# A change to a kernel

A Trainium2 kernel in raw Bass. Each change is traced through the code before it is run; then its result is given, and at the end why.

## The inputs

From the reference program:

~~~python
D_MODEL = 1024
BATCH = 1
SEQ = 256
DEPTH = 2
DEC_BATCH = 8
DEC_SEQ = 4
PAST_LEN = 1024
PAGE_SIZE = 128
HEAD_DIM = 64
ROT_DIM = HEAD_DIM // 4
ROPE_THETA = 500000.0
NORM_EPS = 1e-6
SCALE = HEAD_DIM ** -0.5
NEG_INF = -1e30
TINY = 1e-30
FORCE = 1e9
DIL_PATTERNS = ((128, 1), (512, 4), (2048, 16))
N_DIL = len(DIL_PATTERNS)
A_HEADS = 8
A_KV = 2
A_REP = A_HEADS // A_KV
A_WIDTH = A_HEADS * HEAD_DIM
A_QBLOCK = 128
B_WIDTH = D_MODEL // 2
CONV_W = 3
C_HEADS = 8
C_KV = 2
C_REP = C_HEADS // C_KV
C_WIDTH = C_HEADS * HEAD_DIM
CMP_LEN = 32
CMP_STRIDE = 16
CMP_HIDDEN = 2 * HEAD_DIM
SLC_BLOCK = 64
SLC_TOP = 16
WIN_C = 512
BAND = 128
C_QBLOCK = 64
N_NSA_ROWS = 4
N_BRANCH = 3
IN_NAMES = tuple(n for n, _ in IN_SPLITS)
IN_OFFSETS = tuple(int(v) for v in np.cumsum([w for _, w in IN_SPLITS])[:-1])
N_IN = sum(w for _, w in IN_SPLITS)
kernel_name = 'hybrid_dilated_conv_nsa_decoder_step'
~~~

The reference program's inputs, by name, type and shape:

~~~text
x_prompt: float32 [1, 256, 1024]
x_sample: float32 [8, 4, 1024]
cache_dil1_kv: float32 [2, 8, 128, 2, 2, 64]
cache_dil4_kv: float32 [2, 8, 512, 2, 2, 64]
cache_dil16_kv: float32 [2, 8, 1024, 2, 2, 64]
cache_win_kv: float32 [2, 8, 512, 2, 2, 64]
state_conv: float32 [2, 8, 2, 512]
cache_nsa_kv: float32 [2, 80, 128, 4, 2, 64]
page_table: int32 [8, 8]
norm_g: float32 [2, 1024]
w_in: float32 [2, 1024, 9752]
conv_w: float32 [2, 3, 512]
cmp_pe_k: float32 [2, 32, 64]
cmp_pe_v: float32 [2, 32, 64]
cmp_wk1: float32 [2, 2048, 128]
cmp_wk2: float32 [2, 128, 64]
cmp_wv1: float32 [2, 2048, 128]
cmp_wv2: float32 [2, 128, 64]
w_up_a: float32 [2, 512, 1024]
w_up_b: float32 [2, 512, 1024]
w_up_c: float32 [2, 512, 1024]
w_out: float32 [2, 1024, 1024]
final_norm_g: float32 [1024]
~~~

## The kernel

This version passes the check below. Parts that the changes do not touch are left out, as marked.

~~~python
import concourse.bass as bass
from concourse import mybir
import collections
import numpy as np
FP32 = mybir.dt.float32
BF16 = mybir.dt.bfloat16
I32 = mybir.dt.int32
R32 = mybir.dt.float32r
ALU = mybir.AluOpType
ACT = mybir.ActivationFunctionType
AX = mybir.AxisListType
P = 128
D_MODEL = 1024
KT = D_MODEL // P
DEPTH = 2
SEQ = 256
REQ = 8
NEW = 4
NS = REQ * NEW
T = SEQ + NS
# ... lines 21 to 27 left out
HD = 64
HALF_ROT = 8
THETA = 500000.0
KV = 2
REP = 4
# ... lines 33 to 37 left out
WT = WIDTH // P
CMP_LEN, CMP_STRIDE, SLC = 32, 16, 64
NCP = (SEQ - CMP_LEN) // CMP_STRIDE + 1
NROW = (SEQ // 2 + 16) // 8
POS_ROW = SEQ // 2 // 8
# ... lines 43 to 48 left out
RB = REQ // HB
# ... lines 50 to 52 left out
KEYED = ("d1", "d4", "d16", "win", "slc")
NK = len(KEYED)
VW = NK * P
VCOL = {n: P * i for i, n in enumerate(KEYED)}
A_TYPES = ("d1", "d4", "d16")
FILLS_BANK = (("A", 0, REP - 1), ("A", 1, REP - 1), ("C", 1, REP - 1))
TILES = [("k", t) for t in KEYED] + [("cmp", 0), ("cmp", 1)] + [("q", t, r) for t in range(4) for r in range(REP)] + \
# ... lines 60 to 68 stand in the diff
S_SNEW = S_WNEW + NS
S_SLC = S_SNEW + NS
S_CMP = S_SLC + PAST
S_ALL = S_CMP + 64
MASK_COLS = dict(a=3 * 256, c=256, cmp0=256, cmp1=256, sd4=D4, smix0=MIX, smix1=MIX, swin=WIN,
                 smisc0=P, smisc1=P)
def mask_at():
    at, out = 0, {}
# ... lines 77 to 81 left out
    layer = 0
def of_layer(key, layer):
    return (Now.layer if layer is None else layer, key)
class Signal:
    def __init__(self, nc, name, keys, by=1):
        self.sem, self.by, self.name = nc.alloc_semaphore(name), by, name
# ... lines 88 to 90 left out
    def inc(self, key, layer=None):
        self.raised += 1
        assert self.place[of_layer(key, layer)] == self.raised, (self.name, key)
        return self.sem, self.by
    def at(self, key, layer=None):
        return self.sem, self.by * self.place[of_layer(key, layer)]
class Ring:
    def __init__(self, nc, name, keys, n, by=1, parts=lambda key: 1, free=True, first=0, given=(), restart=False,
# ... lines 99 to 101 left out
        self.full = [nc.alloc_semaphore(f"{name}{b}_full") for b in range(n)]
        self.free = [nc.alloc_semaphore(f"{name}{b}_free") for b in range(n)] if free else None
        self.released = set()
        self.slot, self.nth, self.fills, self.last = {}, {}, {}, {}
# ... lines 106 to 114 left out
    def buf(self, key, layer=None):
        return self.slot[of_layer(key, layer)]
    def fill(self, key, layer=None):
        return self.full[self.buf(key, layer)], self.by
    def is_full(self, key, layer=None):
        return self.full[self.buf(key, layer)], self.by * self.fills[of_layer(key, layer)]
# ... lines 121 to 127 left out
    def is_used(self, key, layer=None):
# ... lines 129 to 134 left out
def prompt_units():
    return [(br, qt, r) for br in "AC" for qt in range(2) for r in range(REP)]
FEATS = [("za", kt) for kt in range(WT)] + [("zc", kt) for kt in range(WT)] + \
        [(kind, kt) for kt in range(WT) for kind in ("h", "c", "b", "zb")]
def unit_types(u):
    br, qt, _ = u
    if br == "C":
        return [("slc", "win")]
    return [A_TYPES] if qt == 0 else [A_TYPES[0:2], A_TYPES[2:3]]
def unit_chunks(u):
    return [(t, kb) for types in unit_types(u) for t in types for kb in range(u[1] + 1)]
# ... lines 146 to 151 left out
def steps(layer):
    out = []
    def splits(item, *quarters):
        return [(kind, item, q) for q in quarters for kind in ("round", "split")]
    def of_tile(kind, n):
        return (kind, ("tok", n // 4) if n < len(TILES) else ("feat", 0), n % 4)
    def tile_splits(*places):
# ... lines 159 to 184 stand in the diff
    units, feats, late = prompt_units(), list(FEATS), []
    def next_feat():
        n = len(FEATS) - len(feats)
        step = [("feat",) + feats.pop(0)]
        return step + (splits(("feat", (n + 2) // 4), (n + 2) % 4) if n + 2 < len(FEATS) else []) + \
# ... lines 190 to 194 left out
    for i, u in enumerate(units):
        out.append(("score", u, 0))
        if i == 0:
            out.append(("gct",))
        if len(unit_types(u)) == 2:
            out += next_feat() + tail(i - 2) + [("score", u, 1)] + late
        else:
            out += (tail(i - 2) if u[0] == "C" else []) + [("exp", u)] + next_feat() + \
                (tail(i - 2) if u[0] == "A" else []) + late + [("scale", u)]
        late = []
        if i >= 2:
            out.append(("pv", units[i - 2]))
            if units[i - 2][0] == "A" and units[i - 2][2] == REP - 1:
# ... lines 208 to 248 left out
    for j, (fh, i) in enumerate(items):
        if j == 0:
            continue
# ... lines 252 to 261 left out
            if ahead < 6:
                out += splits(("up",) + items[ahead], q2)
    return [(layer, s) for s in out]
def start(layer, i):
    return [(layer, ("start", i))] + [(layer, ("square", i))] * (layer > 0)
# ... lines 267 to 274 stand in the diff
            out += [(layer, ("down", i // 4, i % 4))] + start(layer + 1, i)[::-1 if layer + 1 == DEPTH else 1]
            if 2 <= i < 6:
                out += [(layer, (kind, ("down", 1), i - 2)) for kind in ("round", "split")]
            elif i == 6 and layer + 1 < DEPTH:
                out += halves(layer + 1, 0) + halves(layer + 1, 1)
            elif i == 7 and layer + 1 < DEPTH:
                out.append((layer + 1, ("round", ("tok", 0), 2)))
    return out + [(DEPTH, ("root",)), (DEPTH, ("spread",))] + [(DEPTH, ("y", i)) for i in range(KT // 2)]
def trunk_program(nc, a, o):
    ALL = program_steps()
    STEPS = [s for layer, s in ALL if layer == 0]
# ... lines 286 to 289 left out
    of = lambda *kinds: [s for s in STEPS if s[0] in kinds]
# ... lines 291 to 293 left out
    def sb(name, shape, dt=FP32):
        place[name] = row_end[0]
        n = int(np.prod(shape[1:])) * (2 if dt == BF16 else 4)
        row_end[0] += -(-n // 32) * 32
        return nc.alloc_sbuf_tensor_at(name, shape, dt, offset=SBUF_BASE + place[name])
    def rounded(name, shape, tail="_r"):
# ... lines 300 to 338 left out
    w_gc = sb("w_gc", [P, KT, 32])
    gct = sb("gct", [P, 3, 24])
    oT = [sb(f"oT_{m}", [P, WT, T]) for m in "abc"]
    raw_q = [oT[0], oT[2], oT[1], oT[0]]
    raw_v = oT[2]
    qTA = long[:, 0:3 * REP * SEQ].rearrange("p (t r n) -> p t r n", t=3, r=REP)
    w1 = long[:, :].rearrange("p (k l n) -> p k l n", k=2, l=16)
    mT = long[:, 0:KT * T].rearrange("p (k n) -> p k n", k=KT)
    qTC = sb("qTC", [P, REP, SEQ])
    kT = sb("kT", [P, NK, SEQ])
    ktf = kT[:, :, :].rearrange("p t n -> p (t n)")
    kcr, kct = ktf[:, 0:256], ktf[:, 256:512]
    kTn = sb("kTn", [P, NK, NS])
# ... lines 352 to 359 left out
    PT = sb("PT", [P, 2, 768])
    swapped = PT[:, :, :].rearrange("p s n -> p (s n)")[:, 0:REP * T].rearrange("p (r n) -> p r n", r=REP)
# ... lines 362 to 386 left out
    ustart = sb("ustart", [P, WT, REQ, 2])
    conv_w = sb("conv_w", [P, WT, 3])
    tanh = sb("tanh", [P, 4, T])
    prod = sb("prod", [P, T])
    raw_k = [oT[1][:, 0:4, :], prod[:, :].unsqueeze(1)]
    w2 = sb("w2", [P, 2, HD])
    pe_c = sb("pe_c", [P, 2, 16])
# ... lines 394 to 397 left out
    def col(at, n=1):
# ... lines 399 to 417 left out
    for layer, s in ALL:
# ... lines 419 to 454 left out
    BIG = Ring(nc, "big", layered(big_keys), 3, by=16, free=False, first=2, given=[(0, ("tok", 0))], restart=True)
# ... lines 456 to 466 left out
    plain = big
# ... lines 468 to 494 left out
    def high_used_by(layer, k):
        for keys in (gate_keys, up_keys, split_keys):
            if k in keys and keys.index(k) >= 2:
                return layer, keys[keys.index(k) - 2]
# ... lines 499 to 501 left out
    page_keys = [("cmp", which, hb) for hb in range(HB) for which in range(2)] + \
        [("slc", 0, 1), ("slc", 0, 0), ("slc", 1, 0), ("slc", 1, 1)]
    PAGE_PLACES = [paged[0], paged[1], big[0], long]
    PAGE_SLOTS = {("cmp", 0, 0): 1, ("cmp", 1, 0): 0, ("cmp", 0, 1): 1, ("cmp", 1, 1): 0, ("slc", 0, 1): 2,
                  ("slc", 0, 0): 1, ("slc", 1, 0): 0, ("slc", 1, 1): 3}
# ... lines 507 to 509 left out
    PG = [Ring(nc, f"pages_{who}", layered(page_keys), 4, by=16, parts=lambda key, z=z: len(page_share(key, z)),
               free=False, slots=PAGE_SLOTS.get)
          for z, who in enumerate(("pool", "sp"))]
    def pgb(key):
        return PAGE_PLACES[PAGE_SLOTS[key]][:, :].rearrange("p (b g n) -> p b g n", b=RB, g=PAGES)
    sig = lambda name, keys, by=1: Signal(nc, name, layered(keys), by)
    layer_in = sig("layer_in", ["all"], 16 * 5)
    w1_in = sig("w1_in", ["all"], 16)
    x_rounded = Signal(nc, "x_rounded", all_of("start"))
    x_split = Signal(nc, "x_split", [z for z in all_of("start") if z[0] < DEPTH])
    squared = Signal(nc, "squared", all_of("square"))
# ... lines 521 to 527 stand in the diff
    o_split = sig("outputs_split", list(range(3)))
    ROPED = [s[1:] for s in of("rope")]
    roped = sig("roped", ROPED)
    paired = sig("raw_rows_paired", ["all"])
    tanh_done = sig("tanh_done", [s for s in of("feat") if s[1][0] == "z"])
    u_state = sig("conv_state_ready", ["all"])
    maxed = sig("max_ready", UNITS)
    expd = sig("probs_ready", UNITS)
    weighed = sig("weights_ready", [u for u in UNITS if u[0] == "C"])
    a_scaled = sig("mixer_a_probs_scaled", [u for u in UNITS if u[0] == "A"])
    c_scaled = sig("mixer_c_probs_scaled", [u for u in UNITS if u[0] == "C"])
    cmp_scaled = sig("cmp_probs_scaled", [0, 1])
    HIDDEN = [s for s in of("ghidt", "hid") if s[0] == "ghidt" or s[3:] == (0, 1)]
    hid_tanh = sig("hidden_tanh", HIDDEN)
    hid_done = sig("hidden_ready", HIDDEN)
    zeroed = sig("blocks_zeroed", ["all"])
    kc_done = sig("kc_roped", ["p", 0, 1])
    cexpd = sig("cmp_probs_ready", [0, 1])
    smaxed = sig("row_max_ready", [s[1:] for s in of("sexp")])
    sexpd = sig("row_probs_ready", [s[1:] for s in of("sexp")])
    cnormed = sig("cmp_probs_normed", [0, 1])
    so_done = sig("rows_out_ready", of("soA", "soC"))
    b_ready = sig("mixer_b_ready", list(range(WT)))
    o_rounded = sig("outputs_rounded", list(range(3)))
# ... lines 552 to 556 left out
    x_in = [nc.alloc_semaphore(f"x{i}_in") for i in range(KT // 2)]
    first_in = [nc.alloc_semaphore(f"first_weights{q}_in") for q in range(4)]
# ... lines 559 to 566 left out
        before = tanhs[i - 4]
# ... lines 568 to 577 left out
        before = PTR.before(key)
        return pt_used(*before) if before else (None, 0)
    def big_used(layer, key):
        kind = key[0]
# ... lines 582 to 593 left out
        kind, which, hb = key
# ... lines 595 to 618 left out
    def load_pages(queue, key, z, numbers, requests=range(RB)):
        kind, which, hb = key
        if key in page_keys[0:2]:
            queue.wait_ge(*big_used(Now.layer, split_keys[page_keys.index(key) - 2]))
        elif key == ("slc", 0, 1):
            queue.wait_ge(*big_used(Now.layer, ("kA", 1)))
        elif key == ("slc", 1, 1):
# ... lines 626 to 628 left out
        for i in page_share(key, z):
            b, g = divmod(i, PAGES)
            if b in requests:
                src = a["pool"][Now.layer, bass.ds(numbers[hb][i], 1), :, which + 2 * (kind == "slc"), :]
                queue.dma_start(pgb(key)[:, b, g, :], src.rearrange("a p n -> (a p) n")).then_inc(*PG[z].fill(key))
    with nc.Block() as block:
        @block.sync
        def _(sp):
            Now.layer = 0
            def load_x(i):
                sp.dma_start(x[:, 2 * i:2 * i + 2, :], a["x"][:, 2 * i:2 * i + 2, :]).then_inc(x_in[i], 16)
            def load_first(q):
                sp.dma_start(split_part(bigb(("tok", 0)), ("tok", 0), q), split_part(a["w_tok"][0, 0], ("tok", 0), q))\
                    .then_inc(first_in[q], 16)
# ... lines 643 to 649 stand in the diff
                load_first(q)
            for dst, src in CONSTS:
                sp.dma_start(dst, src).then_inc(const_in, 16)
            for layer in LAYERS:
                Now.layer = layer
                n_copies = 0
                copies = [(n, b) for n in ("dil1", "dil4", "dil16", "win") for b in range(REQ)]
                def copy_cache(name, b):
                    old, new = a["cache_" + name], o["kept_" + name]
                    n = old.shape[2]
                    src = old[layer, b, NEW:n, :].rearrange("n c -> (n c)").rearrange("(s e) -> s e", s=16)
                    dst = new[layer, b, 0:n - NEW, :].rearrange("n c -> (n c)").rearrange("(s e) -> s e", s=16)
                    sp.dma_start(dst, src).then_inc(copied, 16)
                for key in loads:
                    if (layer, key) == (0, ("feat", 0)):
                        numbers = page_numbers(sp, 1)
                    if key == ("vA", 0):
                        load_pages(sp, ("cmp", 0, 0), 1, numbers)
                    elif key == ("kA", 1):
                        load_pages(sp, ("cmp", 1, 0), 1, numbers)
                    elif key == ("vA", 1):
                        load_pages(sp, ("cmp", 0, 1), 1, numbers)
                    elif key == ("win", 1):
                        load_pages(sp, ("cmp", 1, 1), 1, numbers)
                    elif key == ("gate", 0, 0):
                        load_pages(sp, ("slc", 0, 1), 1, numbers)
                        load_pages(sp, ("slc", 0, 0), 1, numbers)
                        load_pages(sp, ("slc", 1, 1), 1, numbers, (0, 1))
                        sp.wait_ge(*pages_used(layer, ("slc", 0, 0)))
                    elif key == ("up", 0, 0):
                        load_pages(sp, ("slc", 1, 0), 1, numbers)
                        load_pages(sp, ("slc", 1, 1), 1, numbers, (2, 3))
                    elif key == ("gate", 0, 2):
# ... lines 683 to 695 stand in the diff
                    elif kind == "feat":
                        dst, src = buf[:, :], a["w_feat"][layer, key[1]]
                    elif kind == "kA":
                        dst, src = buf[:, 0:RB * 896], a["k_a"][layer, key[1]]
                    elif kind == "vA":
                        dst, src = buf[:, 0:RB * 896], a["v_a"][layer, key[1]]
                    elif kind == "win":
                        dst, src = buf[:, :], a["kv_win"][layer, key[1]]
                    elif kind == "gate":
                        dst, src = buf[:, :], a["w_gate"][layer, key[1], key[2]]
                    elif kind == "up":
                        dst, src = buf, a["w_up"][layer, key[1], key[2]]
# ... lines 708 to 713 stand in the diff
                    if n_copies < len(copies) and key not in (("tok", 0), ("tok", 1)):
                        for _ in range(3 if kind == "feat" else 2):
                            if n_copies < len(copies):
                                copy_cache(*copies[n_copies])
                                n_copies += 1
                assert n_copies == len(copies)
            for i in range(KT // 2):
                sp.wait_ge(y_ready, i + 1)
                sp.dma_start(o["y"][:, 2 * i:2 * i + 2, :], xnT[:, 2 * i:2 * i + 2, :]).then_inc(y_out, 16)
            sp.wait_ge(copied, 16 * DEPTH * len(copies))
# ... lines 724 to 730 stand in the diff
            def store(dst, src, done=stored_new):
                pool.dma_start(dst, src).then_inc(done, 16)
                return 1
            n_stores, n_new = 0, 0
# ... lines 735 to 742 stand in the diff
                    pool.wait_ge(*PJ.is_used(("proj", TILES.index(("cmp", 1)))))
                    n_stores += store(o["raw_rows"][layer], raw_cmp, stored)
                elif s == ("vturn", 0):
                    for j in (3, 0):
                        pool.wait_ge(*TR.is_used(("vturn", j)))
                    n_stores += store(o["values_prompt"][layer], v_prompt, stored)
                    n_new += store(o["values_new"][layer], v_new)
                elif k == "scale" and s[1][0] == "C":
                    u = s[1]
                    slot = UNITS.index(u) % 2
# ... lines 753 to 775 left out
        def _(pe):
            mm = nc.tensor.matmul
            def precise(out, lhs, rhs, n, weights, quarter, ready=None):
                pe.wait_ge(*split_done.at(("split", weights, quarter)))
# ... lines 780 to 795 left out
            for layer, s in ALL:
                Now.layer = layer
                k = s[0]
                if k == "root":
                    pe.wait_ge(set_up, 4)
                    wait(pe, TR.is_free(s))
                    if layer < DEPTH:
                        pe.wait_ge(*summed.at(("square", KT - 1)))
                        mm(tr(s)[:, 0:T], ones[:, :], total[:, 0:T], start=True, stop=True).then_inc(*TR.fill(s))
                        continue
                    pe.wait_ge(*summed.at(("square", KT - 2)))
                    for n, part in enumerate((total, squared_x[(KT - 1) % 2])):
                        if n:
                            pe.wait_ge(*squared.at(("square", KT - 1)))
# ... lines 810 to 813 left out
                elif k == "rnt":
                    pe.wait_ge(*inverted.at(("root",)))
# ... lines 816 to 818 left out
                elif k == "spread":
                    pe.wait_ge(*inverted.at(("root",)))
# ... lines 821 to 832 left out
                elif k == "gc":
                    wait(pe, PJ.is_free(s))
                    pe.wait_ge(*layer_in.at("all"))
# ... lines 836 to 862 left out
                elif k == "feat":
                    i = FEATS.index(s[1:])
# ... lines 865 to 867 left out
                    wh, wl = parts_of(item, q4)
                    precise(pj(s)[:, 0:T], lambda c: (wh[:, c, :], wl[:, c, :]),
                            lambda c: (xnT_high[:, c, :], xnT_low[:, c, :]), KT, item, q4).then_inc(*PJ.fill(s))
                elif k == "score":
                    _, u, j = s
# ... lines 873 to 879 stand in the diff
                        for g in range(KV):
                            rows = slice(HD * g, HD * (g + 1))
                            q = qTA[rows, A_TYPES.index(t), r, P * qt:P * (qt + 1)] if br == "A" else \
                                qTC[rows, r, P * qt:P * (qt + 1)]
                            last = mm(sc(s + (g,))[:, i * nk:(i + 1) * nk], q, kT[rows, KEYED.index(t), 0:nk],
# ... lines 885 to 887 left out
                elif k == "pturn":
                    u = s[1]
                    slot = UNITS.index(u) % 2
                    pe.wait_ge(*(a_scaled if u[0] == "A" else c_scaled).at(u))
# ... lines 892 to 895 left out
                elif k == "pv":
                    u = s[1]
                    br, qt, r = u
                    okey = ("o", br, qt)
# ... lines 900 to 945 left out
                elif k == "cscore":
                    qt = s[1]
                    wait(pe, SC.is_free(s))
                    pe.wait_ge(*kc_done.at("p"))
# ... lines 950 to 1003 left out
                elif k == "sscore":
                    _, hb, what = s
                    wait(pe, SC.is_free(s))
                    if what in ("d4", "mix"):
                        pe.wait_ge(*BIG.is_full(("kA", hb)))
                        keys = bigb(("kA", hb))[:, 0:RB * 896].rearrange("p (b n) -> p b n", b=RB)
                    elif what == "win":
                        pe.wait_ge(*BIG.is_full(("win", hb)))
# ... lines 1012 to 1019 left out
                    def add(out, qs, ks):
# ... lines 1021 to 1040 left out
                    elif what == "cmp":
                        pe.wait_ge(*kc_done.at(hb))
# ... lines 1043 to 1047 left out
                    else:
                        z = int(what[-1])
                        for pg in PG:
                            pe.wait_ge(*pg.is_full(("slc", 0, hb)))
# ... lines 1052 to 1070 left out
                elif k == "sturn":
                    _, hb, what = s
                    branch, parts = SROWS[what]
                    for br in branch:
                        pe.wait_ge(*sexpd.at((hb, br)))
# ... lines 1076 to 1080 left out
                elif k == "spv":
# ... lines 1082 to 1087 left out
                    if what in ("d4", "mix"):
                        pe.wait_ge(*BIG.is_full(("vA", hb)))
# ... lines 1090 to 1116 left out
                    else:
                        z = int(what[-1])
                        for pg in PG:
                            pe.wait_ge(*pg.is_full(("slc", 1, hb)))
# ... lines 1121 to 1154 left out
        def _(act):
# ... lines 1156 to 1158 left out
            for layer, s in ALL:
                Now.layer = layer
                k = s[0]
                if k == "start":
# ... lines 1163 to 1165 left out
                    if layer == 0:
                        if i == 0:
                            act.wait_ge(g_in, 16)
                        act.wait_ge(x_in[i // 2], 16)
# ... lines 1170 to 1173 left out
                elif k == "square":
# ... lines 1175 to 1177 left out
                    if i >= 2:
                        act.wait_ge(*summed.at(("square", max(i - 2, 1))))
                    f(squared_x[i % 2][:, 0:T], x[:, i, :], ACT.Square).then_inc(*squared.inc(s))
                elif k == "root":
                    act.wait_ge(*TR.is_full(s))
                    dst, src = (rnB, tr(s)[:, 0:T]) if layer < DEPTH else (rn, tr(s)[:, 0:3])
                    f(dst, src, ACT.Sqrt, bias=eps, scale=1.0 / D_MODEL).then_inc(*TR.release(s))
                elif k == "rnt":
# ... lines 1186 to 1193 stand in the diff
                    act.wait_ge(*PJ.is_full(s))
                    kind = TILES[i][0]
                    if TILES[i] in RAW_AFTER:
                        act.wait_ge(*roped.at(RAW_AFTER[TILES[i]]))
                    dst = raw_q[TILES[i][1]][:, TILES[i][2], :] if kind == "q" else raw_k[i // K_SLC][:, i % K_SLC, :] \
                        if kind == "k" else prod[:, :] if i == V_SLC else raw_v[:, i - V_FIRST, :]
                    f(dst, pj(s)[:, 0:T], ACT.Copy, scale=SCALE if kind == "q" else 1.0).then_inc(*PJ.release(s))
                elif k == "vturn":
                    act.wait_ge(*TR.is_full(s))
                    j = s[1]
                    if j == 0:
                        slc = slice(VCOL["slc"], VCOL["slc"] + P)
                        for tt, n in enumerate(PARTS):
                            last = f(v_prompt[:, tt, slc] if tt < 2 else v_new[:, slc], tr(s)[0:n, P * tt:P * (tt + 1)],
# ... lines 1208 to 1212 left out
                elif k == "round":
                    item, q = s[1:]
                    if (layer, item) == (0, ("tok", 0)):
                        act.wait_ge(first_in[q], 16)
# ... lines 1217 to 1254 left out
                elif k == "exp":
                    u = s[1]
                    slot = UNITS.index(u) % 2
                    br, qt, r = u
# ... lines 1259 to 1269 left out
                elif k == "pturn":
                    u = s[1]
                    if u != UNITS[0]:
                        act.wait_ge(*unit_used(UNITS[UNITS.index(u) - 1]))
# ... lines 1274 to 1344 left out
        def _(dve):
# ... lines 1346 to 1356 left out
            def split(high, low, full):
# ... lines 1358 to 1360 left out
            def turn_pairs(part, turned):
                n = part.shape[1]
                cos, sin = (rot_n[:, z, :].unsqueeze(1).to_broadcast([P, n, T]) for z in range(2))
                link(v.stream_shuffle(turned, part, SWAP))
                v.tensor_tensor(turned, turned, sin, ALU.mult)
                link(v.tensor_tensor(part, part, cos, ALU.mult))
                return part, turned
# ... lines 1368 to 1372 left out
            for layer, s in ALL:
# ... lines 1374 to 1381 left out
                elif k == "square":
# ... lines 1383 to 1391 left out
                    else:
                        dve.wait_ge(*summed.at(("square", i - 1)))
                        v.tensor_tensor(total[:, 0:T], total[:, 0:T], squared_x[i % 2][:, 0:T], ALU.add)\
                            .then_inc(*summed.inc(s))
                elif k == "root":
                    dve.wait_ge(*TR.is_used(s))
                    if layer < DEPTH:
                        v.reciprocal(rnB, rnB).then_inc(*inverted.inc(s))
                        dve.wait_ge(*inverted.at(s))
                        continue
# ... lines 1402 to 1406 left out
                elif k == "rots":
# ... lines 1408 to 1411 left out
                elif k == "proj" and TILES[s[1]][0] == "cmp":
                    dve.wait_ge(*PJ.is_full(s))
                    v.tensor_tensor(raw_cmp[:, TILES[s[1]][1], :], pj(s)[:, 0:T], rnB, ALU.mult).then_inc(*PJ.release(s))
                elif k == "norm":
                    i = s[1]
                    v.scalar_tensor_tensor(xnT[:, i, :], x[:, i, :], gT[:, layer, i:i + 1], rnB, ALU.mult, ALU.mult)\
# ... lines 1418 to 1424 stand in the diff
                    two = slice(2 * s[1], 2 * s[1] + 2)
                    dve.wait_ge(*TR.is_full(("spread",)))
                    v.tensor_tensor(xnT[:, two, :], xg[:, two, :],
                                    tr(("spread",))[:, 0:T].unsqueeze(1).to_broadcast([P, 2, T]), ALU.mult)\
                        .then_inc(y_ready, 1)
                elif k == "split":
                    item, q = s[1:]
                    h_part, l_part, full = high_part(item, q), *(split_part(z, item, q) for z in (low(item), bigb(item)))
                    dve.wait_ge(*high_done.at(("round", item, q)))
                    v.tensor_tensor(l_part, full, h_part.bitcast(FP32), ALU.subtract).then_inc(*split_done.inc(s))
                elif k == "gct":
                    dve.wait_ge(*TR.is_used(s))
                    link(v.tensor_scalar(gct[:, 0:2, :], gct[:, 0:2, :], 1.0, 0.5, ALU.add, ALU.mult))
                elif k == "osplit":
                    i = s[1]
                    dve.wait_ge(*o_rounded.at(i))
# ... lines 1441 to 1467 stand in the diff
                        dve.wait_ge(*PJ.is_used(("proj", TILES.index(("cmp", kind)))))
                    dve.wait_ge(*layer_in.at("all"))
                    for kv in range(KV):
                        last = v.tensor_copy(cT[:, :, kv, P:P + 16], pe_c[:, :, :])
                        for par in range(2):
                            pairs = raw_cmp[HD * kv:HD * (kv + 1), :, 0:SEQ].rearrange("p k (n z) -> p k n z", z=2)
                            last = v.tensor_copy(cT[HD * par:HD * (par + 1), :, kv, 0:P], pairs[:, :, :, par])
                    last.then_inc(*paired.inc("all"))
                elif k == "feat":
                    kind, kt = s[1:]
                    if kind == "h":
                        if kt == 0:
                            dve.wait_ge(*layer_in.at("all"))
                            v.memset(uext[:, 0:2], 0.0)
                        v.tensor_copy(uext[:, SEQ + 2:].rearrange("p (b t) -> p b t", t=6)[:, :, 0:2],
                                      ustart[:, kt, :, :])
                        continue
                    dve.wait_ge(*PJ.is_full(s))
                    un = uext[:, SEQ + 2:].rearrange("p (b t) -> p b t", t=6)
                    if kind == "c":
                        dve.wait_ge(*PJ.is_used(("feat", "h", kt)))
                        v.tensor_tensor(uext[:, 2:SEQ + 2], pj(s)[:, 0:SEQ], hsb[:, 0:SEQ], ALU.mult)
                        v.tensor_tensor(un[:, :, 2:6], pj(s)[:, SEQ:T].rearrange("p (b t) -> p b t", t=NEW),
                                        hsb[:, SEQ:T].rearrange("p (b t) -> p b t", t=NEW), ALU.mult)\
# ... lines 1492 to 1508 left out
                    elif kind == "zb":
# ... lines 1510 to 1512 left out
                        v.scalar_tensor_tensor(part, tn, 1.0, pj(s)[:, 0:T], ALU.add, ALU.mult).then_inc(*PJ.release(s))
# ... lines 1514 to 1516 left out
                    else:
                        dve.wait_ge(*tanh_done.at(s))
                        tn = tanh[:, tanh_slot[s], :]
                        v.scalar_tensor_tensor(oT[0 if kind == "za" else 2][:, kt, :], tn, 1.0, pj(s)[:, 0:T],
                                               ALU.add, ALU.mult).then_inc(*PJ.release(s))
                elif k == "score":
                    _, u, j = s
                    br, qt, r = u
# ... lines 1525 to 1532 left out
                    types = unit_types(u)[j]
# ... lines 1534 to 1560 left out
                elif k == "scale":
                    u = s[1]
                    br, qt, r = u
# ... lines 1564 to 1586 left out
                elif k == "ghidt":
# ... lines 1588 to 1597 left out
                    v.scalar_tensor_tensor(g_hid, g_hidt, 1.0, g_hidp, ALU.add, ALU.mult).then_inc(*hid_done.inc(s))
                elif k == "hid" and s[3:] == (1, 1):
                    key = s[0:4]
                    dve.wait_ge(*PJ.is_full(key))
                    dve.wait_ge(*hid_done.at(HIDDEN[HIDDEN.index(s[0:3] + (0, 1)) - 1]))
# ... lines 1603 to 1606 left out
                elif k == "hid" and s[3:] == (0, 1):
# ... lines 1608 to 1613 left out
                    for g in range(KV):
                        last = v.scalar_tensor_tensor(
# ... lines 1616 to 1618 left out
                            ALU.add, ALU.add)
                    last.then_inc(*PJ.release(key))
                    dve.wait_ge(*hid_tanh.at(s))
                    if hb:
                        dve.wait_ge(*PJ.is_full(("vc" if kind else "kc", 0)))
                    v.scalar_tensor_tensor(hid[kind], hidt, 1.0, hidp, ALU.add, ALU.mult)\
                        .then_inc(*hid_done.inc(s))
# ... lines 1626 to 1632 stand in the diff
                    cos, sin = (z[:, 0:min(n, 64)].unsqueeze(1).to_broadcast([P, max(n // 64, 1), min(n, 64)])
                                for z in (blk_c, blk_s))
                    link(v.stream_shuffle(turned, part, SWAP))
                    v.tensor_tensor(by_block(turned), by_block(turned), sin, ALU.mult)
                    link(v.tensor_tensor(by_block(part), by_block(part), cos, ALU.mult))
                    if k == "gkc":
                        for g in range(KV):
                            rows = slice(HD * g, HD * (g + 1))
                            last = v.tensor_tensor(kcz[rows, g, 0:NCP], part[rows, :], turned[rows, :], ALU.add)
                    else:
                        last = v.tensor_tensor(kcT[s[1]], by_block(part), by_block(turned), ALU.add)
                    last.then_inc(*kc_done.inc(who))
                elif k == "gates":
# ... lines 1646 to 1653 left out
                    link(v.tensor_scalar(sg_all, sg_all, 1.0, 0.5, ALU.add, ALU.mult))
# ... lines 1655 to 1672 left out
                elif k == "sexp":
# ... lines 1674 to 1676 left out
                    if what == "slc":
                        dve.wait_ge(*SC.is_used(("sscore", hb, "new")))
# ... lines 1679 to 1709 left out
                elif k in ("soA", "soC"):
# ... lines 1711 to 1729 left out
                    for j, (c, coef) in enumerate(terms):
                        src = ob(okey)[:, c:c + HD]
# ... lines 1732 to 1743 left out
                elif k in ("sgateA", "sgateC"):
# ... lines 1745 to 1747 left out
                    for par in range(2):
                        rows = slice(HD * par, HD * (par + 1))
                        src = tr(s)[rows, 0:P].rearrange("p (b z c t) -> p z c b t", b=RB, z=2, t=NEW)[:, par, :, :, :]
# ... lines 1751 to 1754 left out
                elif k == "up":
# ... lines 1756 to 1761 left out
                    dst = mT[:, ft, :] if i == 0 else prod[:, :]
# ... lines 1763 to 1772 left out
                elif k == "down":
# ... lines 1774 to 1776 left out
                    v.scalar_tensor_tensor(part, pj(s)[:, 0:T], 0.25, part, ALU.mult, ALU.add).then_inc(*PJ.release(s))
# ... lines 1778 to 1801 left out
    key = rb * 1000 + rg * 100 + rt
# ... lines 1803 to 1833 left out
    at, total = mask_at()
# ... lines 1835 to 1847 left out
def layouts(x_prompt, x_sample, cache_dil1_kv, cache_dil4_kv, cache_dil16_kv, cache_win_kv, state_conv, cache_nsa_kv,
            page_table, norm_g, w_in, conv_w, cmp_pe_k, cmp_pe_v, cmp_wk1, cmp_wk2, cmp_wv1, cmp_wv2, w_up_a, w_up_b,
            w_up_c, w_out, final_norm_g):
    A = {}
# ... lines 1852 to 1854 left out
    at, cols = 0, {}
# ... lines 1856 to 1873 left out
    A["w_gc"] = tiles(np.pad(cols["g_c"], ((0, 0), (0, 0), (0, 8))), 32)[:, 0].reshape(D, P, KT, 32)
# ... lines 1875 to 1916 left out
def kernel(**inputs):
# ... lines 1918 to 1940 left out
    for n, t, w in (("dil1", "d1", D1), ("dil4", "d4", D4), ("dil16", "d16", D16), ("win", "win", WIN)):
        z = rows(keys[:, KEYED.index(t)], values[:, KEYED.index(t)])
        outs.append(np.ascontiguousarray(z[:, SEQ - min(w, SEQ):SEQ])[:, None])
        new = z[:, SEQ:].reshape(DEPTH, REQ, NEW, 2, KV, HD)
# ... lines 1945 to 1951 left out
~~~

## The check

Each version is built for the chip and then run in the instruction-level simulator with its race detector on. The run must end, and the outputs must be finite and agree with the reference within bounds. A version can fail by a data race, a semaphore race, a deadlock, NaN or inf, wrong values, a read of memory that it has not written, or a refusal by the build. The simulator fills memory that was never written with NaN and refuses most reads of bytes that still belong to an earlier tile. The race detector takes semaphore waits and drains, with what follows from them, as order. Queue order serves between TensorE's matmuls and transposes, except in the row-tile case below; on another engine it does not order a compute instruction's write after an earlier compute instruction's read, whatever the distance. It also counts as data races, when nothing orders them, two engines on one PSUM bank and 32-partition quadrant, reads included; two matmuls from different row tiles of one tiling mode into one bank and quadrant; and two Pool instructions in which different Q7 cores both read or both write the same 16 partitions, the cores being counted from each operand's start partition. A wait on an engine's compute instruction covers its earlier compute instructions. Most reads of SBUF or PSUM bytes last written under another tensor's name are refused, padding included.

## Change 1, to the kernel above

~~~diff
--- before.py
+++ after.py
@@ -60,9 +60,9 @@
         [("v", t) for t in KEYED]
 V_SLC = TILES.index(("v", "slc"))
 V_FIRST, K_SLC = TILES.index(("v", "d1")), TILES.index(("k", "slc"))
-RAW_AFTER = {("q", 2, 0): ("k", 0), ("q", 3, 0): ("q", 0), ("v", "d1"): ("q", 1), ("v", "slc"): ("k", 1)}
-ROPES = {TILES.index(("k", "win")): ("k", 0), K_SLC: ("k", 1)} | \
-        {TILES.index(("q", t, REP - 1)): ("q", t) for t in range(4)}
+RAW_AFTER = {("q", 2, 0): ("k", 0, 1), ("q", 3, 0): ("q", 0, 1), ("v", "d1"): ("q", 1, 1), ("v", "slc"): ("k", 1, 0)}
+ROPE_AT = {4: ("k", 0, 0), 5: ("k", 1, 0), 7: ("k", 0, 1)} | {9 + 4 * t + 2 * h: ("q", t, h) for t in range(4) for h in range(2)}
+NORM_AT = {10 + 2 * i: i for i in range(KT)}
 MIX = P + K16 + 3 * NS
 S_MIX, S_WIN = D4, D4 + MIX
 S_WNEW = S_WIN + WIN
@@ -159,26 +159,25 @@
         return [of_tile(kind, n) for n in places for kind in ("round", "split")]
     for i in range(len(TILES)):
         out.append(("proj", i))
-        if i < 12:
-            if i + 3 < 14:
-                out.append(of_tile("round", i + 3))
-            out.append(of_tile("split", i + 2))
-        if layer == 0 and i < 2:
-            out += [("square", 4 * i + z) for z in range(4)]
-        root = 0 if layer else 2
-        if i == root:
-            out += [("root",), ("rots",)]
-        elif i == root + 2:
-            out.append(("rnt",))
-        out += [("nlow", z) for z in range(KT) if z == i - 20] + [("norm", z) for z in range(KT) if z == i - 19]
-        if i < 12:
-            pass
-        elif i < 14:
-            out += tile_splits(2 * i - 10, 2 * i - 9)
+        if i == 0:
+            out += [of_tile("split", 2), of_tile("round", 3)]
+            if layer == 0:
+                out += [("square", 3), of_tile("split", 3)] + [("square", z) for z in range(4, KT)]
+            else:
+                out += [of_tile("split", 3), ("root",), ("rots",)]
+        elif i < 4:
+            out += tile_splits(*({1: (4,), 2: (5, 6), 3: (7,)}, {1: (4, 5), 2: (6,), 3: (7,)})[layer][i])
         elif i + 4 < len(TILES) + 2:
             out += tile_splits(i + 4)
-        if i in ROPES:
-            out.append(("rope",) + ROPES[i])
+        if (layer, i) == (0, 3):
+            out += [("root",), ("rots",)]
+        if i == (2 if layer else 5):
+            out.append(("rnt",))
+        for kind, z in (("nround", i - 1), ("nlow", i - 2), ("norm", i)):
+            if z in NORM_AT:
+                out.append((kind, NORM_AT[z]))
+        if i in ROPE_AT:
+            out.append(("rope",) + ROPE_AT[i])
         if i == TILES.index(("cmp", 1)):
             out.append(("pairs",))
     out += [("vturn", 1), ("vturn", 2), ("gc",), ("vturn", 3), ("vturn", 0)]
@@ -267,8 +266,8 @@
 def program_steps():
     halves = lambda layer, q: [(layer, (kind, ("tok", 0), q)) for kind in ("round", "split")]
     starts = [start(0, i) for i in range(KT)]
-    out = sum(starts[0:4], []) + halves(0, 0) + sum(starts[4:], []) + halves(0, 1)
-    out.append((0, ("round", ("tok", 0), 2)))
+    out = sum(starts[0:4], []) + halves(0, 0) + sum(starts[4:], []) + [(0, ("square", 0))] + halves(0, 1)
+    out += [(0, ("square", 1)), (0, ("square", 2)), (0, ("round", ("tok", 0), 2))]
     for layer in range(DEPTH):
         out += steps(layer)
         for i in range(KT):
@@ -521,7 +520,7 @@
     summed = Signal(nc, "squares_summed", [z for z in all_of("square") if z != (DEPTH, ("square", KT - 1))])
     inverted = Signal(nc, "norm_factor_ready", all_of("root"))
     normed = sig("normed", of("norm"))
-    norm_rounded = sig("norm_rounded", of("norm"))
+    norm_rounded = sig("norm_rounded", of("nround"))
     xn_split = sig("xn_split", range(KT))
     high_done = Signal(nc, "weights_rounded", all_of("round"))
     split_done = Signal(nc, "weights_split", all_of("split"))
@@ -643,7 +642,7 @@
             load_x(0)
             load_x(1)
             load_first(0)
-            sp.wait_ge(x_in[1], 16)
+            sp.wait_ge(x_in[0], 16)
             load_x(2)
             load_x(3)
             for q in range(1, 4):
@@ -683,13 +682,12 @@
                         sp.wait_ge(*pages_used(layer, ("slc", 0, 1)))
                     for user in place_used_by(layer, key):
                         sp.wait_ge(*big_used(*user))
-                    if key == ("tok", 0):
-                        for dst, src in ((w_gc[:, :, :], a["w_gc"][layer]), (conv_w[:, :, :], a["conv_w"][layer]),
-                                         (ustart[:, :, :, :], a["conv_state"][layer]), (w2[:, :, :], a["w2"][layer]),
-                                         (pe_c[:, :, :], a["cmp_pe"][layer])):
-                            sp.dma_start(dst, src).then_inc(layer_in.sem, 16)
-                        if layer == 0:
-                            continue
+                    if (layer, key) == (0, ("tok", 0)):
+                        continue
+                    if key == ("tok", 1 if layer == 0 else 0):
+                        layer_loads = [(w_gc[:, :, :], a["w_gc"][layer]), (conv_w[:, :, :], a["conv_w"][layer]),
+                                       (ustart[:, :, :, :], a["conv_state"][layer]), (w2[:, :, :], a["w2"][layer]),
+                                       (pe_c[:, :, :], a["cmp_pe"][layer])]
                     buf, kind = bigb(key), key[0]
                     if kind == "tok":
                         dst, src = buf[:, :], a["w_tok"][layer, key[1]]
@@ -708,6 +706,9 @@
                     else:
                         dst, src = buf[:, :], a["w_out"][layer, key[1]]
                     sp.dma_start(dst, src).then_inc(*ring_of(key).fill(key))
+                    if kind == "tok":
+                        while layer_loads:
+                            sp.dma_start(*layer_loads.pop(0)).then_inc(layer_in.sem, 16)
                     if key == ("feat", 5):
                         sp.wait_ge(*SC.is_full(("score", ("A", 1, REP - 1), 1, KV - 1)))
                         sp.dma_start(long[:, :], a["w1"][layer]).then_inc(*w1_in.inc("all"))
@@ -724,7 +725,7 @@
             sp.wait_ge(y_out, 16 * (KT // 2))
         @block.gpsimd
         def _(pool):
-            pool.wait_ge(first_in[3], 16)
+            pool.wait_ge(*BIG.is_full(("tok", 1), 0))
             for dst, src in LATE:
                 pool.dma_start(dst, src).then_inc(late_in, 16)
             numbers = page_numbers(pool, 0)
@@ -735,8 +736,8 @@
             for layer, s in ALL:
                 Now.layer = layer
                 k = s[0]
-                if s == ("rope", "k", 1):
-                    pool.wait_ge(*roped.at(("k", 1)))
+                if s == ("rope", "k", 0, 1):
+                    pool.wait_ge(*roped.at(("k", 0, 1)))
                     n_stores += store(o["keys_prompt"][layer], kT[:, :, :], stored)
                     n_new += store(o["keys_new"][layer], kTn[:, :, :])
                 elif k == "pairs":
@@ -873,7 +874,7 @@
                     br, qt, r = u
                     nk = P * (qt + 1)
                     if r == 0 and j == 0:
-                        pe.wait_ge(*roped.at(("q", 2 if br == "A" else 3)))
+                        pe.wait_ge(*roped.at(("q", 2 if br == "A" else 3, 1)))
                     for g in range(KV):
                         wait(pe, SC.is_free(s + (g,)))
                     for i, t in enumerate(unit_types(u)[j]):
@@ -1186,8 +1187,8 @@
                     act.wait_ge(*TR.is_full(s))
                     f(rn[:, 0:2], tr(s)[:, 0:2], ACT.Copy)
                     f(rn[0:NS, 2:3], tr(s)[0:NS, 2:3], ACT.Copy).then_inc(*TR.release(s))
-                elif k == "norm":
-                    act.wait_ge(*normed.at(s))
+                elif k == "nround":
+                    act.wait_ge(*normed.at(("norm", s[1])))
                     f(xnT_high[:, s[1], :], xnT[:, s[1], :], ACT.Copy).then_inc(*norm_rounded.inc(s))
                 elif k == "proj" and TILES[s[1]][0] != "cmp":
                     i = s[1]
@@ -1418,7 +1419,7 @@
                         .then_inc(*normed.inc(s))
                 elif k == "nlow":
                     i = s[1]
-                    dve.wait_ge(*norm_rounded.at(("norm", i)))
+                    dve.wait_ge(*norm_rounded.at(("nround", i)))
                     v.tensor_tensor(xnT_low[:, i, :], xnT[:, i, :], xnT_high[:, i, :].bitcast(FP32), ALU.subtract)\
                         .then_inc(*xn_split.inc(i))
                 elif k == "y":
@@ -1441,27 +1442,28 @@
                     v.tensor_tensor(oT_low[i][:, :, :], oT[i][:, :, :], oT_high[i].bitcast(FP32), ALU.subtract)\
                         .then_inc(*o_split.inc(i))
                 elif k == "rope":
-                    kind, t = s[1:]
-                    i = next(j for j in ROPES if ROPES[j] == (kind, t))
-                    for j in {max(i - 1, 0), i}:
+                    kind, t, half = s[1:]
+                    part = slice(2 * half, 2 * half + (1 if (kind, t) == ("k", 1) else 2))
+                    i = {"k": 4 * t, "q": TILES.index(("q", t, 0)) if kind == "q" else 0}[kind] + part.stop - 1
+                    for j in (i - 1, i):
                         dve.wait_ge(*PJ.is_used(("proj", j)))
                     if s[1:] != ROPED[0]:
                         dve.wait_ge(*roped.at(ROPED[ROPED.index(s[1:]) - 1]))
-                    source = raw_q[t][:, :, :] if kind == "q" else raw_k[t]
-                    part, turned = turn_pairs(source, swapped[:, 0:source.shape[1], :])
+                    source = raw_q[t][:, part, :] if kind == "q" else raw_k[t][:, part, :]
+                    plain, turned = turn_pairs(source, swapped[:, 0:source.shape[1], :])
                     if kind == "k":
-                        types = slice(4 * t, min(4 * t + 4, NK))
-                        v.tensor_tensor(kT[:, types, :], part[:, :, 0:SEQ], turned[:, :, 0:SEQ], ALU.add)
-                        last = v.tensor_tensor(kTn[:, types, :], part[:, :, SEQ:T], turned[:, :, SEQ:T], ALU.add)
+                        types = slice(4 * t + part.start, 4 * t + part.stop)
+                        v.tensor_tensor(kT[:, types, :], plain[:, :, 0:SEQ], turned[:, :, 0:SEQ], ALU.add)
+                        last = v.tensor_tensor(kTn[:, types, :], plain[:, :, SEQ:T], turned[:, :, SEQ:T], ALU.add)
                     else:
-                        dst = qTA[:, t, :, :] if t < 3 else qTC[:, :, :]
-                        v.tensor_tensor(dst, part[:, :, 0:SEQ], turned[:, :, 0:SEQ], ALU.add)
+                        dst = qTA[:, t, part, :] if t < 3 else qTC[:, part, :]
+                        v.tensor_tensor(dst, plain[:, :, 0:SEQ], turned[:, :, 0:SEQ], ALU.add)
                         for kv in range(KV):
                             rows = slice(HD * kv, HD * (kv + 1))
                             new, new_turned = (z[rows, :, SEQ:T].rearrange("p r (b t) -> p b r t", b=REQ)
-                                               for z in (part, turned))
+                                               for z in (plain, turned))
                             out = qblk[rows, t, :, :].rearrange("p h (b k r t) -> p (h b) k r t", b=RB, k=KV, r=REP)
-                            last = v.tensor_tensor(out[:, :, kv, :, :], new, new_turned, ALU.add)
+                            last = v.tensor_tensor(out[:, :, kv, part, :], new, new_turned, ALU.add)
                     last.then_inc(*roped.inc(s[1:]))
                 elif k == "pairs":
                     for kind in range(2):
@@ -1626,7 +1628,7 @@
                 elif k in ("gkc", "kc"):
                     who = "p" if k == "gkc" else s[1]
                     dve.wait_ge(*PJ.is_used(s))
-                    dve.wait_ge(*(roped.at(("q", 3)) if who == "p" else kc_done.at("p" if who == 0 else 0)))
+                    dve.wait_ge(*(roped.at(("q", 3, 1)) if who == "p" else kc_done.at("p" if who == 0 else 0)))
                     n = NCP if k == "gkc" else 256
                     part, turned = kcr[:, 0:n], kct[:, 0:n]
                     by_block = lambda z: z.rearrange("p (b n) -> p b n", n=min(n, 64))
~~~

### Trace

1. Hunks, in order.
 - Tables: `RAW_AFTER` gets three-part rope keys; `ROPES` becomes `ROPE_AT`; `NORM_AT` is new.
 - `steps`: the order of splits, squares, root, rnt, norms and ropes; a new step kind `nround`.
 - `program_steps`: layer 0's squares 0 to 2 move ahead of the first projection.
 - `norm_rounded` is keyed by `nround`.
 - SP: the throttle becomes `x_in[0]`; the five `layer_in` loads move behind a token-weight load.
 - Pool: its first wait becomes `BIG.is_full(("tok", 1), 0)`; the key stores move to step `("rope", "k", 0, 1)`.
 - PE: the score wait has a new key. ACT: the rounding moves to `nround`. DVE: nlow's wait, the rope by halves, the gkc wait.

2. Tile numbers. `KEYED` has 5 names, so k is 0..4, cmp 5 and 6, q 7..22, v 23..27; 28 in all. `ROPE_AT` gives 4:(k,0,0), 5:(k,1,0), 7:(k,0,1), and q at 9, 11, 13, 15, 17, 19, 21, 23. No two keys collide, so the dictionary union loses none. `ROPED` is in step order: k00, k10, k01, q00 ... q31, eleven keys.

3. Does each rope wait for the tiles that it reads? `i = {...}[kind] + part.stop - 1`.
 - k00: part 0:2, i=1, waits on proj 0 and 1, emitted after proj 4.
 - k10: `slice(0, 1)`, i=4, waits on 3 and 4, emitted after 5.
 - k01: part 2:4, i=3, waits on 2 and 3.
 - q00: 7+2-1=8, waits on 7 and 8, emitted at 9.
 - q31: 19+4-1=22, waits on 21 and 22, emitted at 23.
 Every tile read is in the waited pair and is projected earlier, so no engine waits on a later step of its own.

4. Shapes. `raw_q[t][:, part, :]` is [128,2,288]; `swapped[:, 0:2, :]` and the broadcast cos have the same extents. For k10 all are [128,1,288], and `types` is `slice(4, 5)`. For k01 `types` is 2:4, so kT's five types are written once each. In the new-token part, `new` is [64,8,2,4] and `out[:, :, kv, part, :]` is [64,8,2,4]; r and t are contiguous in the output, so it keeps three free dims at most. Operands start at partition 0 or 64 together. Legal.

5. Can the scratch `swapped` be rewritten while an earlier rope reads it? Each rope but the first runs `dve.wait_ge(*roped.at(ROPED[ROPED.index(s[1:]) - 1]))`, on the preceding rope's last instruction. That wait also covers the earlier instructions of that rope. Closed.

6. Reuse of raw rows by ACT.
 - Tile 15 (q,2,0) writes oT[1], which is `raw_k[0]`; it waits for k01, raised third, and so for k00 too.
 - Tile 19 (q,3,0) writes oT[0] and waits for (q,0,1), step 11.
 - Tile 23 writes oT[2] and waits for (q,1,1), step 15.
 - Tile 27 writes `prod` and waits for k10, step 5.
 Each is the last half that reads the old rows, and each rope comes earlier than its waiter. While DVE turns one half, ACT writes other columns of the same tensor, so those accesses are disjoint.

7. Splits, layer 0. `program_steps` gives round and split for quarters 0 and 1 and round for 2. After proj 0 come split 2, round 3 and split 3; after proj 1 tile 4; after 2 tiles 5 and 6; after 3 tile 7; after proj i≥4 tile i+4, up to 25 → 29 (feat 0, quarter 1). `next_feat` starts at n+2=2. Layer 1: split 2, round 3, split 3; then 4, 5; then 6; then 7. Every tile is rounded and split once, before its own proj. Round of tile 8 (tok 2) falls at i=4, after proj 3, the last user of tok 0. The buffer waits in `round` are left out of the listing; whether they go by item or by quarter, their user is an earlier PE step.

8. Squares, layer 0. ACT runs square 0, round q1, square 1, square 2, round q2, the proj 0 copy, round 3, square 3, then 4..7. Square 2 waits for `summed` of `max(0, 1)` = 1, which DVE raises after split q1, whose round is earlier on ACT. Square 3 waits for 1 and square 7 for 5. Two `squared_x` slots hold. ACT's proj 0 copy needs PE's proj 0, which needs only quarter 0 and the x parts. Root comes after proj 3, when all eight are queued earlier on both engines. No cycle.

9. Is rnB ready for its readers? Root is at i=3 in layer 0 and i=0 in layer 1. The cmp products at 5 and 6, the ropes from 4 and the norms from 10 follow on DVE, after `dve.wait_ge(*inverted.at(s))`. The rnt at 5 (layer 0) and 2 (layer 1) is after root on PE, so the TR order root, rnt, vturn stands.

10. Norm chain. `NORM_AT` is 10, 12, ..., 24. For z=0: norm at 10, nround at 11, nlow at 12. At i=12 nlow 0 precedes norm 1. For z=7: 24, 25, 26, all below 28. ACT waits for `normed.at(("norm", z))`; DVE waits for `norm_rounded.at(("nround", z))`; the signal's keys are of that kind and in ascending order. Does norm 0, nine steps earlier than before, overwrite live bytes? In layer 1 DVE has consumed every feat and gate of layer 0 through PJ waits, which covers PE's reads of the high and low parts. Whether xnT's storage shares bytes with something in use between steps 10 and 18 stands in left-out lines.

11. SP loads. Layer 0: `tok 0` continues before any use of `layer_loads`; tok 1 sets five pairs, issues its own load, then drains the list, raising `layer_in` 5×16. Layer 1: tok 0 sets and drains. Later token keys find the list empty. Layer 1's five loads still come after `sp.wait_ge(*big_used(*user))` for tok 0, so the ordering against layer 0's readers is the former one. Total 80 per layer agrees with `16 * 5`.

12. Pool. `is_full(("tok", 1), 0)` names that ring slot's first fill. SP issues it after unconditional loads and before anything that needs Pool, so there is no cycle. A second fill of the slot needs PE's use of the first, so the wait cannot be met by a mixture.

13. Key stores. Pool waits for k01, the third rope, which covers all of kT and kTn. The store now follows the `pairs` store (step 6 before step 7), so the order within `stored` swaps. Would a partial count be fooled? The Trainium skill says an intermediate value of a semaphore shared by DMAs in flight does not tell which bytes landed, so a sound waiter takes a total; those waiters are left out. The totals per layer are unchanged.

14. Remaining waits: score uses (q,2,1) or (q,3,1), the last half of the last type needed; gkc uses (q,3,1), the last rope of all. Both cover the earlier halves.

15. Weighing: no printed line shows a missing order, a cycle, an unwritten read or an illegal operand. Unseen lines leave some risk: xnT's placement, and waiters on `stored` or on old rope keys. The riskiest new access is ACT's write of tile 15 over raw key rows that are now turned in two halves, closed by `("q", 2, 0): ("k", 0, 1)`. The forecast is that it passes.

Verdict before the run: it passes the check (chance of passing: 77 in 100).

### Result

The version passed the check. It also gave the right result on a Trainium2 chip.

## Why change 1 passed

A near version deadlocked:

~~~text
DeadlockException: Deadlock detected!
simulate(): machine quiescent with 10 timeline(s) still parked — deadlock:
  Core 0: PL waits for SP, SP waits for PL.
  Core 0: PL is stuck at I-2177 (DMACopy, kernel.py:730): big0_full (Sem119) is 32 and must be >= 112. SP I-533 (DMACopy, kernel.py:708) would add 16, but comes 123 instructions after I-164, where SP is stuck; 9 more instructions would add to it.
  Core 0: SP is stuck at I-164 (TensorLoad, kernel.py:615): late_constants_in (Sem184) is 0 and must be >= 224. PL I-2177 (DMACopy, kernel.py:730) would add 16, but PL is stuck at it; 13 more instructions would add to it.
[cut]
~~~

From that version to this one:

~~~diff
--- before.py
+++ after.py
@@ -726,5 +726,5 @@
         @block.gpsimd
         def _(pool):
-            pool.wait_ge(*BIG.is_full(("tok", 1)))
+            pool.wait_ge(*BIG.is_full(("tok", 1), 0))
             for dst, src in LATE:
                 pool.dma_start(dst, src).then_inc(late_in, 16)
~~~

The place easiest to break is Pool's opening wait. `of_layer` fills a missing layer from `Now.layer`, and Pool's function uses `BIG.is_full` before its own `Now.layer = layer`. SP's function, printed above it, last sets `Now.layer` in `for layer in LAYERS`, so the inherited value is likely the last layer, 1. The explicit 0 in `BIG.is_full(("tok", 1), 0)` keeps the wait on layer 0's load. That rule comes from the code.

The near version lacks the 0. Its message shows `big0_full` at 32 and needed at 112, which is seven fills of 16; two had landed. Pool is stuck at a DMACopy before `late_constants_in` has risen at all (0 of 224, or 14 increments of 16). SP is stuck at a TensorLoad, likely in `page_numbers(sp, 1)`, which the code places at layer 0's `("feat", 0)`. The fill that Pool needs lies behind that load, and the load needs Pool's constants, so the two wait on each other.

With the 0, the awaited load is one that SP issues before that TensorLoad. Pool then loads the constants and SP goes on. The version passed in the simulator and gave the right result on the chip.

The trace in hindsight. Step 12 decided it: it tied the wait to layer 0's load and saw that SP issues that load before needing Pool. It did not say what the 0 guards against, the layer left in `Now.layer` by SP's function, and step 15 ranked ACT's write of tile 15 as the riskiest instead. The recount of the other steps holds: norm 0 moves from step 19 to 10, nine earlier; tile splits end at 25 → 29; `layer_in` gains 80 per layer. Steps 7, 10, 12 and 13 rested partly on left-out lines: the waits in `round`, the place of `xnT`, the slot's reuse, and the waiters on `stored`. The pass settles these for the simulator's checks, and the chip run showed the right result.

To carry over. When a wait with a default layer is placed before its engine's own `Now.layer` assignment, find which layer the default holds there, and check that the load it names is issued before the other engine waits on this one.
